# A change to a kernel

A Trainium2 kernel in raw Bass. Each change is traced through the code before it is run; then its result is given, and at the end why.

## The inputs

From the reference program:

~~~python
D_MODEL = 2048
BATCH = 1
SEQ = 512
DEPTH = 1
N_MEM = 256
N_MIXERS = 2
EXPAND = 2
INNER = EXPAND * D_MODEL
XA_HEADS = 4
XA_WIDTH = INNER // 4
XA_DIM = XA_WIDTH // XA_HEADS
MIX_WIDTH = INNER - XA_WIDTH
DN_HEAD_DIM = 128
DN_V_HEADS = MIX_WIDTH // DN_HEAD_DIM
DN_QK_HEADS = DN_V_HEADS // 2
DN_QK_WIDTH = DN_QK_HEADS * DN_HEAD_DIM
DN_CONV = 4
DN_CHUNK = 64
DN_MIX_COLS = 2 * DN_QK_WIDTH + MIX_WIDTH + 2 * DN_V_HEADS
DN_PROJ = DN_MIX_COLS + XA_WIDTH + INNER
SB_HEAD_DIM = 128
SB_HEADS = MIX_WIDTH // SB_HEAD_DIM
SB_BLOCK = 128
SB_MIX_COLS = 3 * MIX_WIDTH
SB_PROJ = SB_MIX_COLS + XA_WIDTH + INNER
EPS = 1e-6
PE_DIM = 256
MIX_WIDTH_2 = D_MODEL
ML_WIDTH = MIX_WIDTH_2 // 2
ML_HEADS = 4
ML_DV = ML_WIDTH // ML_HEADS
ML_DQK = ML_DV // 2
ML_QK = ML_HEADS * ML_DQK
ML_CONV = 4
ML_CHUNK = 64
HG_WIDTH = MIX_WIDTH_2 - ML_WIDTH
HG_EXPAND = 128
HG_HEADS = HG_WIDTH // HG_EXPAND
HG_DV = HG_WIDTH // HG_HEADS
HG_FDIM = HG_HEADS * HG_EXPAND
HG_CHUNK = 64
def setup_inputs(seed=0):
    out = dict(first_inputs(seed))
    for name, value in second_inputs(seed + 1).items():
        if name != "x":
            out[name + "_2"] = value
    return out
def setup_inputs(seed=0):
    import zlib
    import numpy as np
    out = dict(_drawn_inputs(seed))
    spreads = {}
    factors = {'norm_g': 3.185,
     'mem_norm_g': 8.0,
     'xa_q_norm_g': 8.0,
     'xa_k_norm_g': 8.0,
     'dn_out_norm_g': 20.991,
     'conv_b_2': 40.007,
     'ml_b_i_2': 64.0,
     'ml_norm_w_2': 49.296,
     'hg_norm_w_2': 28.896,
     'pe_norm_w_2': 200.0,
     'norm_w_2': 3.724,
     'hg_lb_2': 5.308,
     'p_2': 7.054,
     'w_pg_2': 8.0,
     'w_pe_2': 7.05}
    for name, (base, spread) in spreads.items():
        noise = np.random.default_rng([zlib.crc32(name.encode()), seed]).standard_normal(out[name].shape)
        drawn = base * np.exp(spread * noise) if base else spread * noise
        out[name] = __import__('jax').numpy.asarray(drawn.astype(out[name].dtype))
    for name, factor in factors.items():
        out[name] = (out[name] * factor).astype(out[name].dtype)
    return out
~~~

## The kernel

This version passes the check below. Parts that the changes do not touch are left out, as marked.

~~~python
from contextlib import ExitStack
import numpy as np
import concourse.bass as bass
from concourse import mybir
F32 = mybir.dt.float32
F32R = mybir.dt.float32r
U32 = mybir.dt.uint32
ALU = mybir.AluOpType
ACT = mybir.ActivationFunctionType
AX = mybir.AxisListType
P = 128
T = 512
D = 2048
KT = D // P
NB = T // P
M = 256
EPS = 1e-6
QKH = 12
VH = 2 * QKH
XH = 4
MLH = 4
HGH = 8
LEVELS = 7
W_MEM = 0
W_AB = 2 * (XH * 256) // P
W_XA = W_AB + 1
W_DN = W_XA + 4 * XH
W_OUT = W_DN + 6 * QKH
W_GATE = W_OUT + 2 * KT
W_ML = W_GATE + 1
W_HG = W_ML + 8 * MLH
W_OUT2 = W_HG + 4 * HGH
W_PE = W_OUT2 + KT
W_PG = W_PE + 2
W_END = W_PG + KT
_o = [0]
def _cols(n):
    _o[0] += n
    return _o[0] - n
C_NORM, C_MEMN = _cols(KT), _cols(KT)
C_XQ, C_XK = _cols(2), _cols(2)
C_DNOUT = _cols(1)
C_ALOG, C_DT = _cols(1), _cols(1)
C_DNCONV = _cols(QKH * 16)
C_NORM2 = _cols(KT)
C_IFB = _cols(1)
C_ML = _cols(MLH * 12)
C_HGL = _cols(2 * HGH)
C_HGN = _cols(HGH)
C_PEN, C_FIN = _cols(KT), _cols(KT)
NPAR = _o[0]
class Steps:
    def __init__(self, eng, sem, pad):
        self.eng, self.sem, self.pad = eng, sem, pad
        self.start, self.loop, self.k, self.last = 0, 0, 0, None
    def did(self, ins, sem=None, value=None):
        if sem is None:
            self.k += 1
            sem, value = self.sem, self.start + self.loop + self.k
        ins.then_inc(sem, 1)
        self.last = (sem, value)
    def wait(self):
        if self.last is not None:
            self.eng.wait_ge(*self.last)
    def settle(self):
        self.eng.sem_inc(self.pad, 1)
    def enter(self, i, per):
        self.start, self.k, self.per, self.last = self.start + self.k, 0, per, None
        self.loop = i * per
        if self.start > 0:
            self.last = (self.sem, self.start + self.loop)
    def leave(self, trips):
        assert self.k == self.per, ("steps in a trip", self.k)
        self.start, self.loop, self.k = self.start + trips * self.per, 0, 0
def tile_at(base, c, i=0, per=0):
    return (base + c) % 2, (base + c) // 2 + (per // 2) * i
def interleave(tiles, steps):
    parts = [("gemm", c, k) for c in range(tiles) for k in range(KT)]
    whole = sum(x[-1] for x in steps)
    order, done, due = [], 0, 0
    for n, part in enumerate(parts):
        while done < len(steps) and due * len(parts) <= n * whole:
            order.append(steps[done])
            due += steps[done][-1]
            done += 1
        order.append(part)
        if part[2] == KT - 1:
            order.append(("evict", part[1]))
    return order + steps[done:]
EARLY = 6
DN_STEPS = ([("qk_norm", 17), ("natural", 6), ("transposed", 5)]
            + [(s, l, g) for l in range(1, LEVELS) for s, g in (("half", 2.5), ("whole", 5))]
            + [(s, n, g) for n in range(NB) for s, g in (("rest", 2), ("update", 1.5), ("output", 2))]
            + [("head_out", 3)])
ML_STEPS = [("ml_scores", 30), ("ml_sums", 30), ("ml_out", 40)]
HG_STEPS = ([("hg_prep", 17), ("hg_diagonal", 3)] + [("hg_level", l, 4) for l in range(LEVELS)]
            + [("hg_state", 4), ("hg_mix", 3), ("hg_out", 4)])
ML_VECTOR_STEPS = 24
HG_VECTOR_STEPS = 26
def build(nc, weights, xT, memT, peT, params, consts, out):
    ctx = ExitStack()
    def sb(name, shape, dt=F32):
        return ctx.enter_context(nc.sbuf_tensor(name, shape, dt))
    def sem(name):
        return ctx.enter_context(nc.semaphore(name))
    with ctx:
# ... lines 107 to 116 left out
        eps = sb("eps", [P, 1])
        nul = sb("nul", [P, 1])
        arena = sb("arena", [P, 21504])
        def at(start, n=T):
            assert start + n <= 21504
            return arena[:, start:start + n]
        def halves(start, n=T):
            return at(start, 2 * n).rearrange("p (a t) -> p a t", a=2)
        stage = at(0, 4 * T).rearrange("p (s t) -> p s t", s=4)
        sqr = halves(2048)
        root, rstd = at(3072), at(3584)
        BASE = 4096
# ... lines 129 to 141 left out
        o_ = BASE
        cv = at(o_, 4 * T).rearrange("p (c t) -> p c t", c=4)
# ... lines 144 to 147 left out
        o_ += 520
        gcb = halves(o_)
        o_ += 1024
        qn, kn = at(o_), at(o_ + T)
        o_ += 1024
        def units(start):
            return at(start, 1024).rearrange("p (a n t) -> p a n t", a=2, n=NB)
        Nm, dT, NmT, X, XT, T1, kd, vn = (units(o_ + 1024 * k) for k in range(8))
        ort, yo = halves(o_), halves(o_ + 5 * 1024)
        o_ += 8 * 1024
        St, rr, uu = (at(o_ + 256 * k, 256).rearrange("p (a t) -> p a t", a=2) for k in range(3))
        o_ += 768
        cb = at(o_, 32).rearrange("p (b q a) -> p b q a", b=NB, q=4)
        cw = at(o_ + 32, 16)
        ke, qd = (at(o_ + 48), kn), (at(o_ + 48 + T), qn)
        assert o_ + 48 + 2 * T <= 20992
        xt = at(BASE, 8192).rearrange("p (k t) -> p k t", k=KT)
        ys = at(BASE + 8192, 8192).rearrange("p (k t) -> p k t", k=KT)
        o_ = BASE
# ... lines 167 to 178 left out
        o_ = BASE
# ... lines 180 to 186 left out
        gemm_ps = [ctx.enter_context(nc.psum_tensor(f"gemm_ps{i}", [P, T], F32)) for i in range(2)]
        bankA, bankB, bankC = (ctx.enter_context(nc.psum_tensor(f"bank{x}", [P, 2, T], F32)) for x in "ABC")
        def quad(bank):
            return bank[:, :, :].rearrange("p a (n t) -> p a n t", n=NB)
        y_dram = nc.dram_tensor("y_scratch", [2 * KT, P, T], F32)
        x2_dram = nc.dram_tensor("x2_scratch", [P, KT, T], F32)
        y2_dram = nc.dram_tensor("y2_scratch", [KT, P, T], F32)
        ml_dram = nc.dram_tensor("ml_scratch", [MLH, 2, T], F32)
        gc_dram = nc.dram_tensor("gc_scratch", [VH, T], F32)
# ... lines 196 to 217 left out
        def gains(c, n=1):
            return par[:, c:c + n]
        def used_before(tile, slot):
            return (tile + 1 - slot) // 2
        FILLS = [W_MEM, W_AB, W_OUT, W_OUT + KT, W_GATE, W_OUT2, W_PE, W_PG]
        CUT_AT = [0, KT, 2 * KT, 3 * KT, 4 * KT, 5 * KT, 6 * KT, 6 * KT + 2]
        GAINED = {0: 0, 1: 1, 4: 2, 7: 3}
        @block.sync
        def _(sp):
            for w in range(2):
                sp.dma_start(w_raw[:, w, :, :], weights[w]).then_inc(raw_loaded[w], 16)
            with sp.Fori(0, (W_END + 1) // 2 - 1) as i:
                for w in range(2):
                    sp.wait_ge(cut[w], i + 1)
                    sp.dma_start(w_raw[:, w, :, :], weights[bass.ds(2 * i + 2 + w, 1)].rearrange(
                        "a p k c -> p (a k) c")).then_inc(raw_loaded[w], 16)
            for w in range(2):
                sp.wait_ge(raw_loaded[w], 16 * ((W_END + 1) // 2))
        @block.gpsimd
        def _(pool):
            def low_tile(w, n):
                pool.wait_ge(s[f"mem_hi{w}"], n + 1)
                pool.tensor_tensor(w_lo[:, w, :, :], w_raw[:, w, :, :], w_hi[:, w, :, :].bitcast(F32),
                                   ALU.subtract).then_inc(cut[w], 1)
            def cut_tile(w, n, i):
                pool.wait_ge(raw_loaded[w], 16 * n + 16)
                if True:
                    pool.wait_ge(gemm_done[w], n)
                pool.tensor_tensor(w_hi[:, w, :, :].rearrange("p k c -> p (k c)"),
                                   w_raw[:, w, :, :].rearrange("p k c -> p (k c)"),
                                   nul[:, 0:1].to_broadcast([P, KT * P]), ALU.add).then_inc(pool_step, 1)
                pool.wait_ge(pool_step, 2 * i + w + 1)
                pool.tensor_tensor(w_lo[:, w, :, :], w_raw[:, w, :, :], w_hi[:, w, :, :].bitcast(F32),
                                   ALU.subtract).then_inc(cut[w], 1)
# ... lines 252 to 259 left out
        def _(pe):
# ... lines 261 to 275 left out
            def square_sums(q, width=T):
                for k in range(KT):
                    pe.wait_ge(s["squared"], KT * q + k + 1)
                    pe.matmul(bankA[:, 0, 0:width], ones, sqr[:, k % 2, 0:width], start=(k == 0),
                              stop=(k == KT - 1)).then_inc(s["sq_summed"], 1)
# ... lines 281 to 343 left out
            def dn_mix(step, j):
                if step[0] == "qk_norm":
                    for a in range(2):
                        pe.wait_ge(s["dq_sq"], 2 * j + a + 1)
                        pe.matmul(bankA[:, a, :], ones, sqr[:, a, :], start=True, stop=True).then_inc(s["dq_sum"], 1)
                elif step[0] == "natural":
                    pe.wait_ge(s["dq_norm"], 2 * j + 2)
                    for n in range(NB):
                        last = pe.transpose(bankB[:, 0, n * P:n * P + P], kn[:, n * P:n * P + P], ident)
                    last.then_inc(s["nat"], 1)
                    for a in range(2):
                        for n in range(NB):
                            last = pe.transpose(bankC[:, a, n * P:n * P + P], cv[:, 2 + a, n * P:n * P + P], ident)
                    last.then_inc(s["nat_v"], 1)
                    for n in range(NB):
                        b = slice(n * P, n * P + P)
                        pe.matmul(bankA[:, 0, b], kn[:, b], kn[:, b], start=True, stop=True)
                        last = pe.matmul(bankA[:, 1, b], kn[:, b], qn[:, b], start=True, stop=True)
                    last.then_inc(s["pair"], 1)
                elif step[0] == "transposed":
# ... lines 364 to 369 left out
                elif step[0] == "half":
                    pe.wait_ge(s["x_ready"], j + 1)
                    if step[1] > 1:
                        pe.wait_ge(s["lvl"], (LEVELS - 1) * j + step[1] - 1)
                    else:
                        pe.wait_ge(s["nT_sbuf"], j + 1)
# ... lines 376 to 380 left out
                elif step[0] == "whole":
                    pe.wait_ge(s["t1_sbuf"], (LEVELS - 1) * j + step[1])
                    if step[1] == 1:
                        pe.wait_ge(s["kd_ready"], j + 1)
# ... lines 385 to 392 left out
                elif step[0] == "rest":
                    if step[1] > 0:
                        pe.wait_ge(s["s_ready"], 3 * j + step[1])
                        for a in range(2):
                            last = pe.matmul(bankA[:, 0, a * P:a * P + P], ke[a][:, step[1] * P:step[1] * P + P],
# ... lines 398 to 418 left out
                elif step[0] == "head_out":
                    for a in range(2):
                        pe.wait_ge(s["o_sq"], 2 * j + a + 1)
                        pe.matmul(bankB[:, a, :], ones, sqr[:, a, :], start=True, stop=True).then_inc(s["o_sum"], 1)
            def dn_trip(g, j, tiles=True, mix=True):
                for step in interleave(6 if tiles else 0, DN_STEPS if mix else []):
                    if step[0] == "gemm":
                        gemm(W_DN, step[1], step[2], None, g, 6)
                    elif step[0] != "evict":
                        dn_mix(step, j)
# ... lines 429 to 448 left out
            def run_sum(q):
                pe.wait_ge(s["sq_acc"], KT * (q - 1))
                pe.matmul(bankA[:, 0, :], ones, root, start=True, stop=True).then_inc(s["run_summed"], 1)
            pe.wait_ge(s["o_root"], 2 * QKH)
            run_sum(2)
            for k in range(KT):
# ... lines 455 to 460 left out
            def ml_mix(step, j):
# ... lines 462 to 486 left out
                elif step[0] == "ml_out":
# ... lines 488 to 490 left out
                    last.then_inc(s["m_sum"], 1)
            def ml_trip(g, j, tiles=True, mix=True):
                for step in interleave(8 if tiles else 0, ML_STEPS if mix else []):
                    if step[0] == "gemm":
                        gemm(W_ML, step[1], step[2], None, g, 8)
                    elif step[0] != "evict":
                        ml_mix(step, j)
# ... lines 498 to 500 left out
            for step in interleave(4, ML_STEPS):
                if step[0] == "gemm":
                    gemm(W_HG, step[1], step[2])
                elif step[0] != "evict":
                    ml_mix(step, MLH - 1)
            def hg_mix(step, j):
                if step[0] == "hg_prep":
                    pe.wait_ge(s["h_cut"], j + 1)
# ... lines 509 to 514 left out
                elif step[0] == "hg_level":
                    l = step[1]
                    pe.wait_ge(s["h_wr"], LEVELS * j + l + 1)
                    w = (h_w0, h_w1)[l % 2]
                    for n in range(NB):
# ... lines 520 to 533 left out
                elif step[0] == "hg_out":
                    pe.wait_ge(s["h_sr"], j + 1)
                    pe.wait_ge(s["h_pred"], LEVELS * j + LEVELS)
                    for n in range(NB):
                        b = slice(n * P, n * P + P)
# ... lines 539 to 543 left out
                    pe.wait_ge(s["h_osq"], j + 1)
                    pe.matmul(bankC[:, 1, :], ones, sqr[:, 0, :], start=True, stop=True).then_inc(s["h_osum"], 1)
            def hg_trip(g, j, tiles=True, mix=True):
                for step in interleave(4 if tiles else 0, HG_STEPS if mix else []):
                    if step[0] == "gemm":
                        gemm(W_HG, step[1], step[2], None, g, 4)
                    elif step[0] != "evict":
                        hg_mix(step, j)
# ... lines 552 to 597 left out
        def _(v):
            d = Steps(v, dve_step, pad)
            def op(make, *args, sem=None, value=None):
                d.wait()
                d.did(make(*args), sem, value)
            def copy_after(make, *args, sem=None, value=None):
                d.wait()
                d.settle()
                d.did(make(*args), sem, value)
            def scaled(dst, base, c, i=0, per=0, width=T, rows=P):
                slot, n = tile_at(base, c, i, per)
                v.wait_ge(gemm_done[slot], n + 1)
                op(v.tensor_tensor, dst, gemm_ps[slot][0:rows, 0:width], rstd[0:rows, 0:width], ALU.mult,
                   sem=evicted[slot], value=n + 1)
            def reciprocal_root(q, width=T):
                v.wait_ge(s["root_ready"], q + 1)
                op(v.reciprocal, rstd[:, 0:width], root[:, 0:width], sem=s["rstd_ready"], value=q + 1)
# ... lines 615 to 618 left out
                def product(k):
                    op(v.tensor_scalar, stage[:, k % 4, 0:width], src[:, k, :], gains(gain + k), None, ALU.mult,
                       sem=s["staged"], value=KT * GAINED[f] + k + 1)
# ... lines 622 to 724 left out
            def dn_mix(step, j):
                if step[0] == "qk_norm":
                    d.wait()
                    d.settle()
                    d.did(v.tensor_copy(cb, cols[:, :, :, bass.ds(2 * j, 2)] if not isinstance(j, int)
                                        else cols[:, :, :, 2 * j:2 * j + 2]))
                    v.wait_ge(s["gc_loaded"], 16 * j + 16)
                    for a in range(2):
                        for n in range(NB):
                            g_row = gcb[:, a, n * P:n * P + P]
                            op(v.tensor_scalar, dT[:, a, n, :], g_row, cb[:, n, 0, a:a + 1], 0.0,
                               ALU.subtract, ALU.min)
                            op(v.tensor_scalar, Nm[:, a, n, :], g_row, cb[:, n, 0, a:a + 1], 0.0,
                               ALU.subtract, ALU.max,
                               sem=s["diff"] if (a, n) == (1, NB - 1) else None, value=j + 1)
                    for a, (dst, scale) in enumerate(((qn, P ** -0.5), (kn, 1.0))):
                        v.wait_ge(s["dq_root"], 2 * j + a + 1)
                        op(v.reciprocal, T1[:, a, 0:NB, :].rearrange("p n t -> p (n t)"),
                           T1[:, a, 0:NB, :].rearrange("p n t -> p (n t)"))
                        op(v.scalar_tensor_tensor, dst, cv[:, a, :], scale,
                           T1[:, a, 0:NB, :].rearrange("p n t -> p (n t)"), ALU.mult, ALU.mult,
                           sem=s["dq_norm"], value=2 * j + a + 1)
                elif step[0] == "natural":
                    v.wait_ge(s["pair"], j + 1)
                    v.wait_ge(s["expd"], 3 * j + 2)
                    for a in range(2):
                        for n in range(NB):
                            op(v.scalar_tensor_tensor, Nm[:, a, n, :], bankA[:, 0, n * P:n * P + P],
                               cb[:, n, 1, a:a + 1], Nm[:, a, n, :], ALU.mult, ALU.mult,
                               sem=s["n_ready"] if (a, n) == (1, NB - 1) else None, value=j + 1)
                    for a in range(2):
                        op(v.tensor_tensor, dT[:, a, :, :], dT[:, a, :, :], quad(bankA)[:, 1, :, :], ALU.mult)
                elif step[0] == "transposed":
# ... lines 758 to 762 left out
                    v.wait_ge(s["nT_sbuf"], j + 1)
                    copy_after(v.copy_predicated, XT[:, :, :, :].rearrange(flat),
                               lowT[:, 0:1, :].to_broadcast([P, 8, P]), quad(bankC).rearrange(flat),
                               sem=s["x_ready"], value=j + 1)
                    op(v.tensor_tensor, dT[:, :, :, :].rearrange(flat), dT[:, :, :, :].rearrange(flat),
                       incl[:, None, :].to_broadcast([P, 8, P]), ALU.mult)
                    for a in range(2):
                        for n in range(NB):
                            op(v.tensor_scalar, kd[:, a, n, :], bankB[:, 0, n * P:n * P + P],
                               cb[:, n, 2, a:a + 1], None, ALU.mult,
                               sem=s["kd_ready"] if (a, n) == (1, NB - 1) else None, value=j + 1)
                elif step[0] == "half" and step[1] == 2:
                    v.wait_ge(s["expd"], 3 * j + 3)
                    for a in range(2):
                        op(v.tensor_tensor, ke[a], kn, gcb[:, a, :], ALU.mult)
                        op(v.tensor_tensor, qd[a], qn, gcb[:, a, :], ALU.mult)
                elif step[0] == "whole":
                    flat = "p a n t -> p (a n) t"
                    v.wait_ge(s["dd"], (LEVELS - 1) * j + step[1])
                    if step[1] < LEVELS - 1:
                        copy_after(v.copy_predicated, X[:, :, :, :].rearrange(flat),
# ... lines 784 to 807 left out
                            mark = dict(sem=s["s_ready"] if a else None, value=3 * j + n + 1)
# ... lines 809 to 813 left out
                elif step[0] == "head_out":
                    v.wait_ge(s["gate"], 2 * j + 2)
                    for a in range(2):
# ... lines 817 to 820 left out
                        op(v.tensor_tensor, yo[:, a, :], yo[:, a, :], z_g[:, a, :], ALU.mult,
                           sem=s["dy_ready"], value=2 * j + a + 1)
            def dn_trip(g, j, tiles=True, mix=True):
                for step in interleave(6 if tiles else 0, DN_STEPS if mix else []):
                    if step[0] == "evict":
                        dn_evict(step[1], g)
                    elif step[0] != "gemm":
                        dn_mix(step, j)
            op(v.memset, raw[:, 0:3], 0.0)
            dn_trip(0, None, mix=False)
            with v.Fori(0, QKH - 1) as j:
                d.enter(j, DN_VECTOR_STEPS)
                dn_trip(j + 1, j)
            d.leave(QKH - 1)
            def add_tile(dst, base, c, i=0, per=0, q=None):
                slot, n = tile_at(base, c, i, per)
                v.wait_ge(gemm_done[slot], n + 1)
                op(v.tensor_tensor, dst, gemm_ps[slot][:, :], dst, ALU.add, sem=evicted[slot], value=n + 1)
                if q is not None:
                    add_squares(q, c if per == 0 else 2 * i + 2 + c, c)
            def add_squares(q, k, c):
                done = KT * (q - 2) + k + 1
                v.wait_ge(s["sq_run"], done)
                if isinstance(k, int) and k == 0:
                    op(v.tensor_copy, root, sqr[:, c, :], sem=s["sq_acc"], value=done)
                else:
                    op(v.tensor_tensor, root, root, sqr[:, c, :], ALU.add, sem=s["sq_acc"], value=done)
# ... lines 848 to 914 left out
            op(v.memset, m_raw[:, 0:3], 0.0)
            def head_copy(dst, src, at0, i, n):
                d.wait()
                d.settle()
                d.did(v.tensor_copy(dst, src[:, at0 + n * i:at0 + n * i + n] if isinstance(i, int)
                                    else src[:, bass.ds(at0 + n * i, n)]))
# ... lines 921 to 938 left out
            def ml_mix(step, j):
# ... lines 940 to 969 left out
                elif step[0] == "ml_out":
# ... lines 971 to 973 left out
                    for a in range(2):
                        op(v.scalar_tensor_tensor, m_h[:, a, :], m_h[:, a, :], m_gain[:, a:a + 1], m_den,
                           ALU.mult, ALU.mult)
                        op(v.tensor_tensor, m_y[:, a, :], m_h[:, a, :], m_g[:, a, :], ALU.mult,
                           sem=s["m_yr"] if a else None, value=j + 1)
            def ml_trip(g, j, tiles=True, mix=True):
                for step in interleave(8 if tiles else 0, ML_STEPS if mix else []):
                    if step[0] == "evict":
                        ml_evict(step[1], g)
                    elif step[0] != "gemm":
                        ml_mix(step, j)
                if tiles:
                    v.wait_ge(s["m_gate"], g + 1)
                    op(v.tensor_tensor, m_g[:, :, :], m_o[:, :, :], m_z[:, :, :], ALU.mult,
                       sem=s["m_gated"], value=g + 1)
                d.wait()
# ... lines 990 to 994 left out
            def hg_evict(c, g):
                first = isinstance(g, int) and g == 0
                if c == 0 and not first:
                    v.wait_ge(s["h_gs"], g)
                if c == 3 and not first:
                    v.wait_ge(s["h_vT"], g)
                scaled((hg_in, hq_in, hf_in, hi_in)[c], W_HG, c, g, 4)
# ... lines 1002 to 1008 left out
            def by_pair(x, l):
                return x.rearrange("p (b t) -> p b t", t=2 << l)
            blocks = "p (n t) -> p n t"
            def exponents(l, j):
                h = 1 << l
                bv, dv = by_pair(h_b, l), by_pair((h_d, h_d1)[l % 2], l)
                ref = bv[:, :, h - 1:h].to_broadcast([P, T // (2 * h), h])
                op(v.tensor_tensor, dv[:, :, h:2 * h], bv[:, :, h:2 * h], ref, ALU.subtract)
                op(v.tensor_tensor, dv[:, :, 0:h], ref, bv[:, :, 0:h], ALU.subtract,
                   sem=s["h_dr"], value=LEVELS * j + l + 1)
            def merge(l, j):
                v.wait_ge(s["h_pr"], LEVELS * j + l + 1)
                d.wait()
                d.settle()
                d.did(v.copy_predicated(h_a.rearrange(blocks, n=NB), lowT[:, l:l + 1, :].to_broadcast([P, NB, P]),
                                        bankA[:, l % 2, :].rearrange(blocks, n=NB)),
                      s["h_pred"], LEVELS * j + l + 1)
            def hg_mix(step, j):
                if step[0] == "hg_prep":
                    d.wait()
# ... lines 1029 to 1045 left out
                elif step[0] == "hg_level":
# ... lines 1047 to 1052 left out
                    if l + 1 < LEVELS:
                        exponents(l + 1, j)
                    v.wait_ge(s["h_ex"], LEVELS * j + l + 1)
                    op(v.tensor_tensor, by_pair(w, l)[:, :, h:2 * h], by_pair(h_q, l)[:, :, h:2 * h],
                       dv[:, :, h:2 * h], ALU.mult)
# ... lines 1058 to 1078 left out
                elif step[0] == "hg_out":
# ... lines 1080 to 1083 left out
                    op(v.tensor_tensor, h_y, h_rt, h_gate, ALU.mult, sem=s["h_yr"], value=j + 1)
            def hg_trip(g, j, tiles=True, mix=True):
                for step in interleave(4 if tiles else 0, HG_STEPS if mix else []):
                    if step[0] == "evict":
                        hg_evict(step[1], g)
                    elif step[0] != "gemm":
                        hg_mix(step, j)
# ... lines 1091 to 1094 left out
            def low_part(f, k, src):
                v.wait_ge(act_hi, CUT_AT[f] + k + 1)
                op(v.tensor_tensor, a_lo[:, k, :], src, a_hi[:, k, :].bitcast(F32), ALU.subtract,
                   sem=act_lo, value=CUT_AT[f] + k + 1)
# ... lines 1099 to 1130 left out
            def gated(c, base, i=0, per=0):
                slot, n = tile_at(base, c, i, per)
                k = c if per == 0 else 2 * i + 2 + c
                x_, e_ = ((xt[:, k, :], ets[:, k, :]) if isinstance(k, int) else
                          (a[:, bass.ds(k, 1), :].rearrange("p k t -> p (k t)") for a in (xt, ets)))
                v.wait_ge(gemm_done[slot], n + 1)
                op(v.tensor_tensor, stage[:, c, :], gemm_ps[slot][:, :], rstd, ALU.mult, sem=evicted[slot],
                   value=n + 1)
                v.wait_ge(s["sg_out"], k + 1)
                op(v.tensor_tensor, stage[:, c, :], stage[:, c, :], e_, ALU.mult)
                op(v.tensor_tensor, x_, x_, stage[:, c, :], ALU.add, sem=s["x_new"], value=k + 1)
                add_squares(4, k, c)
# ... lines 1143 to 1154 left out
        def _(act):
            d = Steps(act, act_step, pad)
            def op(dst, src, func, sem=None, value=None, **kw):
                d.wait()
                d.did(act.activation(dst, src, func, **kw), sem, value)
# ... lines 1160 to 1180 left out
            act.dma_start(con[:, 0:4, :], consts[:, 0:4, :]).then_inc(const_loaded, 16)
            act.dma_start(con[:, 4:4 + 2 * LEVELS, :], consts[:, 4:4 + 2 * LEVELS, :]).then_inc(const_loaded, 16)
            def high_tile(t):
                w, n = tile_at(W_MEM, t)
                act.wait_ge(raw_loaded[w], 16 * n + 16)
                if n > 0:
                    act.wait_ge(gemm_done[w], n)
                op(w_hi[:, w, :, :], w_raw[:, w, :, :], ACT.Copy, s[f"mem_hi{w}"], n + 1)
# ... lines 1189 to 1225 left out
            for h in range(XH):
                for step in XA_ORDER:
# ... lines 1228 to 1248 left out
                    elif step[0] == "values":
                        act.wait_ge(s["y_ready"], 2 * h + 2)
                        act.dma_start(y_dram[VH + 2 * h:VH + 2 * h + 2].rearrange("a p t -> p a t"),
                                      xy[:, :, :]).then_inc(s["y_stored"], 16)
            def load_decay(j):
                rows = gc_dram[bass.ds(2 * j, 2), :] if not isinstance(j, int) else gc_dram[2 * j:2 * j + 2, :]
                act.dma_start(gcb[:, :, :], rows[None, :, :].to_broadcast([P, 2, T])).then_inc(s["gc_loaded"], 16)
            def gates(g):
                for c in range(2):
                    slot, n = tile_at(W_DN, c, g, 6)
                    act.wait_ge(evicted[slot], n + 1)
                    op(z_g[:, c, :], z_in[:, c, :], ACT.Silu, s["gate"], 2 * g + c + 1)
            def dn_mix(step, j):
                if step[0] == "qk_norm":
                    for a in range(2):
                        op(sqr[:, a, :], cv[:, a, :], ACT.Square, s["dq_sq"], 2 * j + a + 1)
                    for a in range(2):
                        act.wait_ge(s["dq_sum"], 2 * j + a + 1)
                        op(T1[:, a, :, :].rearrange("p n t -> p (n t)"), bankA[:, a, :], ACT.Sqrt, s["dq_root"],
                           2 * j + a + 1, bias=eps[:, :])
                    act.wait_ge(s["diff"], j + 1)
                    op(dT[:, :, :, :], dT[:, :, :, :], ACT.Exp, s["expd"], 3 * j + 1)
                    op(Nm[:, :, :, :], Nm[:, :, :, :], ACT.Exp, s["expd"], 3 * j + 2, scale=-1.0)
                    op(gcb[:, :, :], gcb[:, :, :], ACT.Exp, s["expd"], 3 * j + 3)
                elif step[0] == "natural":
                    act.wait_ge(s["nat_v"], j + 1)
                    for a in range(2):
                        op(vn[:, a, :, :].rearrange("p n t -> p (n t)"), bankC[:, a, :], ACT.Copy, s["vn_sbuf"],
                           2 * j + a + 1)
                elif step[0] == "transposed":
                    act.wait_ge(s["nT"], j + 1)
                    op(NmT[:, :, :, :], quad(bankC), ACT.Copy, s["nT_sbuf"], j + 1)
                elif step[0] == "half":
                    act.wait_ge(s["t1"], (LEVELS - 1) * j + step[1])
                    op(T1[:, :, :, :], quad(bankA), ACT.Copy, s["t1_sbuf"], (LEVELS - 1) * j + step[1])
                elif step[0] == "update":
                    act.wait_ge(s["u"], NB * j + step[1] + 1)
                    op(uu[:, :, :], bankB[:, 0, 0:2 * P].rearrange("p (a t) -> p a t", a=2), ACT.Copy, s["u_sbuf"],
                       NB * j + step[1] + 1)
                elif step[0] == "head_out":
                    act.wait_ge(s["o"], NB * j + NB)
                    for a in range(2):
                        op(sqr[:, a, :], bankC[:, a, :], ACT.Square, s["o_sq"], 2 * j + a + 1)
                    for a in range(2):
                        act.wait_ge(s["o_sum"], 2 * j + a + 1)
                        op(ort[:, a, :], bankB[:, a, :], ACT.Sqrt, s["o_root"], 2 * j + a + 1, bias=eps[:, :],
                           scale=1.0 / P)
                    act.wait_ge(s["dy_ready"], 2 * j + 2)
                    y_rows = y_dram[bass.ds(2 * j, 2)] if not isinstance(j, int) else y_dram[2 * j:2 * j + 2]
                    act.dma_start(y_rows.rearrange("a p t -> p a t"), yo[:, :, :]).then_inc(s["dy_stored"], 16)
            def dn_trip(g, j, tiles=True, mix=True):
                for step in interleave(6 if tiles else 0, DN_STEPS if mix else []):
                    if step[0] == "evict" and step[1] >= 2:
                        act.wait_ge(s["conv"], 4 * g + step[1] - 1)
                        op(cv[:, step[1] - 2, :], cv[:, step[1] - 2, :], ACT.Silu, s["silu"], 4 * g + step[1] - 1)
                    elif step[0] not in ("gemm", "evict"):
                        dn_mix(step, j)
                if tiles:
                    gates(g)
                    load_decay(g)
                if mix:
                    act.wait_ge(s["dy_stored"], 16 * j + 16)
            dn_trip(0, None, mix=False)
            with act.Fori(0, QKH - 1) as j:
                d.enter(j, 0)
                dn_trip(j + 1, j)
            d.leave(QKH - 1)
            def load_early(k):
                act.dma_start(stage[:, k % 4:k % 4 + 2, :], y_dram[k:k + 2].rearrange("a p t -> p a t")).then_inc(
                    s[f"early_y{k // 2 % 2}"], 16)
            for k in range(0, 4, 2):
                load_early(k)
            for w in range(2):
                act.wait_ge(gemm_done[w], used_before(W_OUT, w))
            for step in interleave(EARLY, DN_STEPS):
                if step[0] == "gemm":
                    if step[1] == 0:
# ... lines 1326 to 1332 left out
                elif step[0] != "evict":
                    dn_mix(step, QKH - 1)
                    if step[0] == "natural":
                        act.wait_ge(s["dq_norm"], 2 * QKH)
                        act.wait_ge(s["gate"], 2 * QKH)
                        act.dma_start(xt[:, 0:EARLY, :], xT[:, 0:EARLY, :]).then_inc(s["early_x"], 16)
            act.wait_ge(s["dy_stored"], 16 * QKH)
            act.dma_start(xt[:, EARLY:KT, :], xT[:, EARLY:KT, :]).then_inc(s["src_loaded"], 16)
            act.wait_ge(s["y_stored"], 16 * XH)
            act.dma_start(ys, y_dram[KT:2 * KT].rearrange("a p t -> p a t")).then_inc(s["ys_loaded"], 16)
            act.wait_ge(s["ys_loaded"], 16)
            squares_and_high(None, 3, ys, gain=False)
            def run_square(q, k, c):
                if not isinstance(k, int) or KT * (q - 2) + k >= 2:
                    act.wait_ge(s["sq_acc"], KT * (q - 2) + k - 1)
                src = xt[:, k, :] if isinstance(k, int) else xt[:, bass.ds(k, 1), :].rearrange("p k t -> p (k t)")
                d.wait()
                d.settle()
                d.did(act.activation(sqr[:, c, :], src, ACT.Square), s["sq_run"], KT * (q - 2) + k + 1)
            def run_squares(q, base):
                def one(k, c, slot, n):
                    act.wait_ge(evicted[slot], n + 1)
                    run_square(q, k, c)
                for c in range(2):
                    one(c, c, *tile_at(base, c))
                with act.Fori(0, KT // 2 - 1) as i:
                    d.enter(i, 0)
                    for c in range(2):
                        one(2 * i + 2 + c, c, *tile_at(base + 2, c, i, 2))
                d.leave(KT // 2 - 1)
            def run_root(q):
                act.wait_ge(s["run_summed"], q - 1)
                op(root, bankA[:, 0, :], ACT.Sqrt, s["root_ready"], q + 1, bias=eps[:, :], scale=1.0 / D)
# ... lines 1366 to 1385 left out
            def ml_mix(step, j):
# ... lines 1387 to 1395 left out
                elif step[0] == "ml_out":
# ... lines 1397 to 1402 left out
                    act.dma_start(y_rows.rearrange("a p t -> p a t"), m_y[:, :, :]).then_inc(s["m_yst"], 16)
            def ml_trip(g, j, tiles=True, mix=True):
                for step in interleave(8 if tiles else 0, ML_STEPS if mix else []):
                    if step[0] == "evict" and step[1] in (4, 5):
# ... lines 1407 to 1428 left out
            act.wait_ge(s["m_yst"], 16 * MLH)
            def hg_mix(step, j):
                if step[0] == "hg_prep":
                    slot, n = tile_at(W_HG, 2, j, 4)
# ... lines 1433 to 1439 left out
                elif step[0] == "hg_level":
                    act.wait_ge(s["h_dr"], LEVELS * j + step[1] + 1)
                    x = (h_d, h_d1)[step[1] % 2]
                    op(x, x, ACT.Exp, s["h_ex"], LEVELS * j + step[1] + 1)
# ... lines 1444 to 1450 left out
                elif step[0] == "hg_out":
# ... lines 1452 to 1457 left out
                    act.dma_start(y_row.rearrange("a p t -> p (a t)"), h_y).then_inc(s["h_yst"], 16)
            def hg_trip(g, j, tiles=True, mix=True):
                for step in interleave(4 if tiles else 0, HG_STEPS if mix else []):
                    if step[0] not in ("gemm", "evict"):
                        hg_mix(step, j)
                if tiles:
                    slot, n = tile_at(W_HG, 0, g, 4)
                    act.wait_ge(evicted[slot], n + 1)
                    op(h_gate, hg_in, ACT.Silu, s["h_gs"], g + 1)
                if mix:
                    act.wait_ge(s["h_yst"], 16 * j + 16)
# ... lines 1469 to 1473 left out
            def load_y2(k):
                n = min(2, KT - 1 - k)
                act.dma_start(stage[:, k % 4:k % 4 + n, :], y2_dram[k:k + n].rearrange("a p t -> p a t")).then_inc(
                    s[f"early_y{k // 2 % 2}"], 16)
# ... lines 1478 to 1507 left out
            def gate(c, base, i=0, per=0):
                slot, n = tile_at(base, c, i, per)
                k = c if per == 0 else 2 * i + 2 + c
                act.wait_ge(evicted[slot], n + 1)
                op(stage[:, c, :], stage[:, c, :], ACT.Sigmoid, s["sg_out"], k + 1)
                act.wait_ge(s["x_new"], k + 1)
                run_square(4, k, c)
# ... lines 1515 to 1526 left out
XA_ORDER = ([("gemm", c, k) if k < KT else ("evict", c) for c in range(2) for k in range(KT + 1)]
# ... lines 1528 to 1530 left out
DN_VECTOR_STEPS = 74
def kernel(**inputs):
# ... lines 1533 to 1535 left out
    def tiles(w):
        k, c = w.shape
        return w.reshape(k // D, KT, P, c // P, P).transpose(0, 3, 2, 1, 4).reshape(-1, P, KT, P)
    def padded(w, at, columns):
        r = np.zeros((D, P), np.float32)
        for start, c in zip(at, columns):
            r[:, start:start + c.shape[1]] = c
        return tiles(r)
    w = f["dn_w_in"][0]
    qk, mix = QKH * P, VH * P
# ... lines 1546 to 1571 left out
    def by_row_block(a, width):
        return np.ascontiguousarray(a.T.reshape(-1, P, width).transpose(1, 0, 2))
# ... lines 1574 to 1609 left out
    handles = [nc.dram_tensor(n, a.shape, F32, kind="ExternalInput").ap() for n, a in arrays.items()]
    out = nc.dram_tensor("y_out", (P, KT, T), F32, kind="ExternalOutput").ap()
# ... lines 1612 to 1615 left out
~~~

## The check

Each version is built for the chip and then run in the instruction-level simulator with its race detector on. The run must end, and the outputs must be finite and agree with the reference within bounds. A version can fail by a data race, a semaphore race, a deadlock, NaN or inf, wrong values, a read of memory that it has not written, or a refusal by the build. The simulator fills memory that was never written with NaN and refuses most reads of bytes that still belong to an earlier tile.

## Change 1, to the kernel above

~~~diff
--- before.py
+++ after.py
@@ -88,10 +88,10 @@
             order.append(("evict", part[1]))
     return order + steps[done:]
 EARLY = 6
-DN_STEPS = ([("qk_norm", 17), ("natural", 6), ("transposed", 5)]
+DN_STEPS = ([("qk_norm", 24), ("natural", 6), ("transposed", 5)]
             + [(s, l, g) for l in range(1, LEVELS) for s, g in (("half", 2.5), ("whole", 5))]
             + [(s, n, g) for n in range(NB) for s, g in (("rest", 2), ("update", 1.5), ("output", 2))]
-            + [("head_out", 3)])
+            + [("head_out", 5)])
 ML_STEPS = [("ml_scores", 30), ("ml_sums", 30), ("ml_out", 40)]
 HG_STEPS = ([("hg_prep", 17), ("hg_diagonal", 3)] + [("hg_level", l, 4) for l in range(LEVELS)]
             + [("hg_state", 4), ("hg_mix", 3), ("hg_out", 4)])
@@ -153,7 +153,7 @@
         def units(start):
             return at(start, 1024).rearrange("p (a n t) -> p a n t", a=2, n=NB)
         Nm, dT, NmT, X, XT, T1, kd, vn = (units(o_ + 1024 * k) for k in range(8))
-        ort, yo = halves(o_), halves(o_ + 5 * 1024)
+        ort, yo = halves(o_), halves(o_ + 6 * 1024)
         o_ += 8 * 1024
         St, rr, uu = (at(o_ + 256 * k, 256).rearrange("p (a t) -> p a t", a=2) for k in range(3))
         o_ += 768
@@ -766,6 +766,7 @@
                                sem=s["x_ready"], value=j + 1)
                     op(v.tensor_tensor, dT[:, :, :, :].rearrange(flat), dT[:, :, :, :].rearrange(flat),
                        incl[:, None, :].to_broadcast([P, 8, P]), ALU.mult)
+                    v.wait_ge(s["dy_stored"], 16 * j + 16)
                     for a in range(2):
                         for n in range(NB):
                             op(v.tensor_scalar, kd[:, a, n, :], bankB[:, 0, n * P:n * P + P],
@@ -827,6 +828,7 @@
                     elif step[0] != "gemm":
                         dn_mix(step, j)
             op(v.memset, raw[:, 0:3], 0.0)
+            v.sem_inc(s["dy_stored"], 16)
             dn_trip(0, None, mix=False)
             with v.Fori(0, QKH - 1) as j:
                 d.enter(j, DN_VECTOR_STEPS)
@@ -1258,14 +1260,15 @@
                     slot, n = tile_at(W_DN, c, g, 6)
                     act.wait_ge(evicted[slot], n + 1)
                     op(z_g[:, c, :], z_in[:, c, :], ACT.Silu, s["gate"], 2 * g + c + 1)
-            def dn_mix(step, j):
+            def qk_roots(g):
+                for a in range(2):
+                    op(sqr[:, a, :], cv[:, a, :], ACT.Square, s["dq_sq"], 2 * g + a + 1)
+                for a in range(2):
+                    act.wait_ge(s["dq_sum"], 2 * g + a + 1)
+                    op(T1[:, a, :, :].rearrange("p n t -> p (n t)"), bankA[:, a, :], ACT.Sqrt, s["dq_root"],
+                       2 * g + a + 1, bias=eps[:, :])
+            def dn_mix(step, j, g=None):
                 if step[0] == "qk_norm":
-                    for a in range(2):
-                        op(sqr[:, a, :], cv[:, a, :], ACT.Square, s["dq_sq"], 2 * j + a + 1)
-                    for a in range(2):
-                        act.wait_ge(s["dq_sum"], 2 * j + a + 1)
-                        op(T1[:, a, :, :].rearrange("p n t -> p (n t)"), bankA[:, a, :], ACT.Sqrt, s["dq_root"],
-                           2 * j + a + 1, bias=eps[:, :])
                     act.wait_ge(s["diff"], j + 1)
                     op(dT[:, :, :, :], dT[:, :, :, :], ACT.Exp, s["expd"], 3 * j + 1)
                     op(Nm[:, :, :, :], Nm[:, :, :, :], ACT.Exp, s["expd"], 3 * j + 2, scale=-1.0)
@@ -1285,6 +1288,9 @@
                     act.wait_ge(s["u"], NB * j + step[1] + 1)
                     op(uu[:, :, :], bankB[:, 0, 0:2 * P].rearrange("p (a t) -> p a t", a=2), ACT.Copy, s["u_sbuf"],
                        NB * j + step[1] + 1)
+                    if step[1] == NB - 1 and g is not None:
+                        act.wait_ge(s["s_ready"], 3 * j + 3)
+                        load_decay(g)
                 elif step[0] == "head_out":
                     act.wait_ge(s["o"], NB * j + NB)
                     for a in range(2):
@@ -1293,21 +1299,22 @@
                         act.wait_ge(s["o_sum"], 2 * j + a + 1)
                         op(ort[:, a, :], bankB[:, a, :], ACT.Sqrt, s["o_root"], 2 * j + a + 1, bias=eps[:, :],
                            scale=1.0 / P)
+                    if g is not None:
+                        qk_roots(g)
                     act.wait_ge(s["dy_ready"], 2 * j + 2)
                     y_rows = y_dram[bass.ds(2 * j, 2)] if not isinstance(j, int) else y_dram[2 * j:2 * j + 2]
                     act.dma_start(y_rows.rearrange("a p t -> p a t"), yo[:, :, :]).then_inc(s["dy_stored"], 16)
-            def dn_trip(g, j, tiles=True, mix=True):
-                for step in interleave(6 if tiles else 0, DN_STEPS if mix else []):
+            def dn_trip(g, j, mix=True):
+                for step in interleave(6, DN_STEPS if mix else []):
                     if step[0] == "evict" and step[1] >= 2:
                         act.wait_ge(s["conv"], 4 * g + step[1] - 1)
                         op(cv[:, step[1] - 2, :], cv[:, step[1] - 2, :], ACT.Silu, s["silu"], 4 * g + step[1] - 1)
                     elif step[0] not in ("gemm", "evict"):
-                        dn_mix(step, j)
-                if tiles:
-                    gates(g)
+                        dn_mix(step, j, g)
+                if not mix:
+                    qk_roots(g)
                     load_decay(g)
-                if mix:
-                    act.wait_ge(s["dy_stored"], 16 * j + 16)
+                gates(g)
             dn_trip(0, None, mix=False)
             with act.Fori(0, QKH - 1) as j:
                 d.enter(j, 0)
@@ -1316,6 +1323,7 @@
             def load_early(k):
                 act.dma_start(stage[:, k % 4:k % 4 + 2, :], y_dram[k:k + 2].rearrange("a p t -> p a t")).then_inc(
                     s[f"early_y{k // 2 % 2}"], 16)
+            act.wait_ge(s["dy_stored"], 16 * QKH)
             for k in range(0, 4, 2):
                 load_early(k)
             for w in range(2):
@@ -1336,7 +1344,7 @@
                         act.wait_ge(s["dq_norm"], 2 * QKH)
                         act.wait_ge(s["gate"], 2 * QKH)
                         act.dma_start(xt[:, 0:EARLY, :], xT[:, 0:EARLY, :]).then_inc(s["early_x"], 16)
-            act.wait_ge(s["dy_stored"], 16 * QKH)
+            act.wait_ge(s["dy_stored"], 16 * QKH + 16)
             act.dma_start(xt[:, EARLY:KT, :], xT[:, EARLY:KT, :]).then_inc(s["src_loaded"], 16)
             act.wait_ge(s["y_stored"], 16 * XH)
             act.dma_start(ys, y_dram[KT:2 * KT].rearrange("a p t -> p a t")).then_inc(s["ys_loaded"], 16)
~~~

### Trace

1. Hunks in order.
   - `DN_STEPS` weights: `qk_norm` 17→24, `head_out` 3→5. This touches the interleaving on PE, vector and act.
   - `yo` moves from `o_ + 5 * 1024` (T1's bytes) to `o_ + 6 * 1024` (kd's bytes).
   - Vector `transposed`: a new wait, `dy_stored >= 16 * j + 16`, before the kd writes.
   - Vector prologue: `v.sem_inc(s["dy_stored"], 16)`.
   - Act: `qk_roots(g)` is split off (sqr, bankA, T1, dq_sq, dq_sum, dq_root) and called in `head_out` of trip j.
   - Act `update` at n=3: `s_ready` wait, then `load_decay(g)` into gcb.
   - Act `dn_trip`: the end-of-trip `dy_stored` wait goes; `gates` now comes last.
   - Act after the loop: a wait of 16*QKH before `load_early`; the final wait becomes 16*QKH+16.

2. Interleave by hand. Weights: 24+6+5 = 35, six levels at 7.5 = 45, four chunks at 5.5 = 22, plus 5, total 107 over 96 gemm parts. `qk_norm` is at n=0. `natural`: 24*96/107 = 21.5, so n=22. `transposed`: 26.9, so 27. `half` 1: 31.4, so 32. `head_out`: 102*96/107 = 91.5, so n=92. All three engines build the list from one constant, so their orders agree. `head_out` falls inside tile 5, after evicts 2, 3, 4 (parts 47, 63, 79) and before evict 5.

3. Does `qk_roots(g)` read finished cv? It reads `cv[:, 0..1]`, which act's own `Silu` fills at evicts 2 and 3, both earlier in act's list. Each act op waits for its predecessor through `d.wait()`, so the chain reaches `Square`. cv[3], whose Silu follows at evict 5, is not read. The data is ready.

4. Can act's wait on `dq_sum` hang? In trip j=0, `head_out` calls `qk_roots(1)`: dq_sq goes to 3, 4, then act waits for dq_sum 3, 4. PE supplies those in its next trip's `qk_norm`, the first item. Before that PE has gemm parts 92–95 of tile 5. Vector meanwhile needs gate 2 (from `gates(0)`) and the roots, which act issued before `qk_roots`; so it can finish `head_out`. PE's `qk_norm` waits only on dq_sq. In the prologue, `qk_roots(0)` needs dq_sum 1, 2 from PE's trip 0, again its first item; the following `load_decay(0)` then frees vector's `gc_loaded >= 16`. At j=10, `qk_roots(11)` needs dq_sum 23, 24 from PE's trailing `qk_norm`. The PE lines that start the trailing part are left out, as is the body of gemm; no printed line shows a cycle.

5. Are sqr and bankA free at that time? `head_out` waits for both `o_sum` increments before `qk_roots` overwrites sqr, so PE's reads of it are complete. Formerly dq_sq followed the `dy_ready` wait; now it precedes it. Could vector still be reading bankA when PE writes it for g? The printed late use is `rest`, whose result vector must turn into rr before PE's update product; that handshake is left out. Vector's `head_out` handles bankC's output, whose rewrite in `natural` waits on dq_norm 2g+2, a later vector step. The printed lines show no bankA reader left over.

6. T1: act writes roots into it near the end of trip j. Its trip-j readers are vector's reciprocals, the `scalar_tensor_tensor` ops after them that form qn and kn, and PE's `whole` products. Act has already waited for `o >= 4j+4`, and by the Trainium skill's TensorE page matmuls complete in program order, so the `whole` reads are past. The old yo store from T1 was what the dropped end-of-trip wait protected; yo no longer lies there.

7. yo in kd. PE's last kd uses come before the final `o`; vector forms yo after the act roots that follow `o`, on the lines left out around 817–820. The reverse hazard is the DMA reading yo while the next trip writes kd. The counter: initial 16, store j raises it to 16j+32. Vector at j=0 needs 16 (its own increment); j=1 needs 32 (store 0); j=5 needs 96 (store 4); j=11 needs 192 (store 10). Hence kd is written only after the store has landed.

8. Can two stores share the count ambiguously? Store j+1 needs `dy_ready` of j+1, which comes after vector's wait for store j in the same trip. So one store at a time is in flight. The vector increment precedes every dy_ready, so it is ordered before all stores. After the loop 11 stores give 192 = 16*12, matching the new wait before `load_early`; the twelfth gives 208, matching the last. The Trainium skill's DMA page advises a dedicated semaphore that is 0 at first DMA use; here it is 16. Every wait is nevertheless a full multiple reached by one definite set of increments, though enforcement by the build is not shown.

9. gcb: `load_decay(g)` overwrites it at `update` n=3. Printed readers in trip j: vector's diffs, act's in-place Exp, vector's ke/qd in `half` 2. The wait `s_ready >= 3j+3` stands after vector's third state update, and vector's ops are chained, so those reads are done. Whether vector reads gcb for chunk 3 lies in left-out lines; only three state updates exist per head. gc_loaded: 16 from the prologue, 32 during trip 0, 192 during trip 10, as vector's `16 * j + 16` asks.

10. z_g and the act/vector step counts. `gates(g)` still follows act's `dy_ready` wait, so vector has finished with z_g. The new vector wait and sem_inc are not counted by `did`, so 74 still holds. All moved act ops carry named semaphores, so `d.enter(j, 0)` holds; the last op before leaving the loop is still the gate Silu.

11. Trailing head: g is None, so neither `qk_roots` nor `load_decay` runs. The early xt load covers 4096–7168, below the kd and T1 bytes, and keeps its dq_norm and gate waits. `natural` at n=22 precedes part 32, the first part needing a freed slot, so evict 0 waiting on early_x would still be served. The ys load comes after 208.

12. Weighing: each removed wait has a replacement with matching counts, and the act–PE exchange across trips has no visible cycle. The riskiest new access is the kd write over yo being stored; `v.wait_ge(s["dy_stored"], 16 * j + 16)` closes it. Residual doubt is the mixed engine/DMA semaphore and left-out bankA and gcb readers. The version is expected to pass.

Verdict before the run: it passes the check (chance of passing: 77 in 100).

### Result

The version failed with a data race.

~~~text
RaceCondition: Single-core race (core 0)
READ(arena) without proper synchronization with prior op WRITE(arena) which is Activation instruction #185, but this READ is only synchronized with Activation instructions through #183.
Prior Instruction I-9244 : ACT Activation wait:S[dq_root]>=R[Activation_tmp_9227] out=[dt.float32@arena_set+5632:[[21504, 128], [1, 512]]] in=[dt.float32@arena_set+5632:[[21504, 128], [1, 512]], 0, 1, 0] func=ActivationFunctionType.Silu  update:S[silu]++1
Current Instruction I-2424 :  PE Matmult out=[dt.float32@bankC_set+512:[[1024, 128], [1, 128]]] in=[dt.float32@con_set+128:[[2304, 128], [1, 128]], dt.float32@arena_set+5632:[[21504, 128], [1, 128]]] start_tensor_calc=True stop_tensor_calc=True is_transpose=True tile_size=(128, 128) tile_position=(0, 0) 
~~~

## Trying a fix

The message is a read race in the arena: a PE transpose (current line) reads offset 5632 = 4096 + 3 * 512, which is `cv[:, 3, :]`, into the second half of bankC. The ACT `Silu` (prior line, #185) writes it; PE is synchronised only through #183. PE's `natural` waits for `dq_norm` at 2j+2, which follows `dq_root`. Those roots used to follow all four Silus. The change's `qk_roots(g)` call in `head_out` runs at part 92, before evict 5 after part 95, so `dq_norm` no longer covers the last Silu. `cv[2]`, from evict 4, stays covered. PE must wait for that Silu itself: `silu` reaches 4g+4, hence 4j+4 when read. Moving `qk_roots` after evict 5 would also order it, but would undo its placement. No other printed PE read of cv lacks cover.

~~~diff
--- before.py
+++ after.py
@@ -349,4 +349,5 @@
                 elif step[0] == "natural":
                     pe.wait_ge(s["dq_norm"], 2 * j + 2)
+                    pe.wait_ge(s["silu"], 4 * j + 4)
                     for n in range(NB):
                         last = pe.transpose(bankB[:, 0, n * P:n * P + P], kn[:, n * P:n * P + P], ident)
~~~

The wait counts the Silu of `cv[3]`: 4 for head 0, 48 for head 11. No cycle shows: ACT needs PE's `dq_sum`, given in `qk_norm` before `natural`, and `conv` from a vector evict that precedes the vector's `dq_norm`. Later `silu` increments follow the counted ones on ACT. The remaining risk is a second lost ordering, such as `z_in` read by the later `gates`, or the mixed `dy_stored` counts; left-out lines decide both. Chance of passing: 85 in 100.

The patched version passed the check.

The run confirms that `pe.wait_ge(s["silu"], 4 * j + 4)` closes the race and that no second fault shows in the check; the patched version was not run on a chip. The patch cures the fault and keeps the whole change. It orders slightly more than the fault needs: the `kn` transposes into bankB, which read no cv, now wait for the Silu too. The wait could stand after `last.then_inc(s["nat"], 1)`. The forecast's "left-out lines decide both" is false for `dy_stored`: the increments and waits on which the change rests are printed; the `z_in` risk was a guess at left-out lines.

## Why change 1 failed

Before the change, act's chained waits protected the transposes: with squares and roots in the next trip's `qk_norm`, dq_norm implied all four Silus. The deciding rule is in the message and in the Trainium skill's architecture overview: engines synchronize only through semaphores. On a chip PE could transpose values from before the Silu; the 22 gemm parts ahead of `natural` make that less likely but order nothing (not run).

The trace in hindsight. Step 3 stopped short: "cv[3], whose Silu follows at evict 5, is not read." That holds for `qk_roots` alone. The step asked whether the moved code's inputs were ready and never asked which later readers had relied on the roots coming after all the Silus. Step 2 had already placed `head_out` before evict 5, so following dq_norm from the printed `natural` block back to act would have stopped one Silu short.

Step 4 followed the same handshake only for a hang. In step 12, "each removed wait has a replacement with matching counts" holds only for the explicit waits: the move also removed an implied order that no wait replaced. Step 12 was wrong to rank the kd write over yo as the riskiest access and to leave the cv[3] pair out of its residual doubt. The prologue is safe, since there `qk_roots(0)` follows all the Silus. The interleave positions and the dy_stored and gc_loaded counts recount correctly, and the patched version passed with them unchanged.

To carry over. When a producer step that raises a semaphore is moved earlier on its engine, list the reads and writes it has jumped ahead of. For each access on another engine that was ordered after them only by that semaphore or one derived from it, check whether it touches the same bytes and either of the two is a write, or, in PSUM, whether the two touch the same bank and quadrant, reads included.
